# A change to a kernel

A Trainium2 kernel in raw Bass. Each change is traced through the code before it is run; then its result is given, and at the end why.

## The inputs

From the reference program:

~~~python
D_MODEL = 1024
BATCH = 1
SEQ = 512
DEPTH = 2
MEM_LEN = 256
EPS = 1e-6
N_EVEN = (DEPTH + 1) // 2
N_ODD = DEPTH // 2
HEAD_DIM = 64
SWA_Q_HEADS = (D_MODEL // 2) // HEAD_DIM
SWA_KV_HEADS = SWA_Q_HEADS // 4
WINDOW = 128
SWA_Q_COLS = SWA_Q_HEADS * HEAD_DIM
SWA_KV_COLS = SWA_KV_HEADS * HEAD_DIM
SWA_COLS = SWA_Q_COLS + 2 * SWA_KV_COLS
RWKV_HEADS = (D_MODEL // 2) // HEAD_DIM
RWKV_WIDTH = RWKV_HEADS * HEAD_DIM
RWKV_DECAY_RANK = 64
RWKV_A_RANK = 64
RWKV_GATE_RANK = 128
RWKV_COLS = 3 * RWKV_WIDTH + RWKV_DECAY_RANK + RWKV_A_RANK + RWKV_GATE_RANK
RWKV_LN_EPS = 64e-5
EVEN_IN_COLS = SWA_COLS + RWKV_COLS
EVEN_MIX_WIDTH = SWA_Q_COLS + RWKV_WIDTH
GLA_HEADS = 4
GLA_KEY_WIDTH = D_MODEL // 2
GLA_VAL_WIDTH = D_MODEL
GLA_DK = GLA_KEY_WIDTH // GLA_HEADS
GLA_DV = GLA_VAL_WIDTH // GLA_HEADS
GLA_GATE_RANK = 16
GLA_GATE_NORM = 16.0
GLA_CHUNK = 64
ODD_IN_COLS = 2 * GLA_KEY_WIDTH + 2 * GLA_VAL_WIDTH + GLA_GATE_RANK
XA_HEADS = 4
XA_HEAD_DIM = 128
~~~

The reference program's inputs, by name, type and shape:

~~~text
x: float32 [1, 512, 1024]
mem: float32 [1, 256, 1024]
norm_mix: float32 [2, 1024]
norm_xattn: float32 [2, 1024]
norm_moe: float32 [2, 1024]
norm_final: float32 [1024]
ev_w_in: float32 [1, 1024, 2560]
ev_sinks: float32 [1, 8]
ev_mu: float32 [1, 1792]
ev_w0: float32 [1, 512]
ev_w2: float32 [1, 64, 512]
ev_a0: float32 [1, 512]
ev_a2: float32 [1, 64, 512]
ev_g2: float32 [1, 128, 512]
ev_k_k: float32 [1, 512]
ev_k_a: float32 [1, 512]
ev_r_k: float32 [1, 8, 64]
ev_lnx_w: float32 [1, 512]
ev_lnx_b: float32 [1, 512]
ev_w_out: float32 [1, 1024, 1024]
od_w_in: float32 [1, 1024, 3088]
od_gate_up: float32 [1, 16, 512]
od_gate_b: float32 [1, 512]
od_onorm: float32 [1, 256]
od_w_out: float32 [1, 1024, 1024]
mem_norm: float32 [1024]
mem_wk: float32 [1024, 512]
mem_wv: float32 [1024, 512]
xa_wq: float32 [2, 1024, 512]
xa_wo: float32 [2, 512, 1024]
moe_w_group: float32 [2, 1024, 4]
moe_b_group: float32 [2, 4]
moe_w_expert: float32 [2, 1024, 32]
moe_b_expert: float32 [2, 32]
moe_w1: float32 [2, 32, 1024, 512]
moe_w3: float32 [2, 32, 1024, 512]
moe_w2: float32 [2, 32, 512, 1024]
~~~

## The kernel

This version passes the check below. Parts that the changes do not touch are left out, as marked.

~~~python
from contextlib import ExitStack
import concourse.bass as bass
from concourse import mybir
from concourse.alu_op_type import AluOpType as ALU
F32 = mybir.dt.float32
I32 = mybir.dt.int32
U32 = mybir.dt.uint32
ACT = mybir.ActivationFunctionType
AX = mybir.AxisListType
P = 128
SEQ, D, MEM = 512, 1024, 256
KD = D // P
TT = SEQ // P
MT = MEM // P
HD = 64
CH = 128
# ... lines 17 to 29 left out
PARAMS = {}
NPAR = 0
# ... lines 32 to 34 left out
    PARAMS[_name] = (NPAR, _n)
    NPAR += _n
LOADS = [("ev_q", 2), ("ev_kvx", 0), ("ev_r", 1), ("ev_k", 2), ("ev_v", 0), ("ev_o0", 1), ("ev_o1", 2),
# ... lines 38 to 57 left out
class Steps:
# ... lines 59 to 65 left out
    def then(self, ins):
        self.did(ins)
        self.settle()
    def enter(self, i, per):
        self.outer, self.per = self.base + self.n, per
        self.base, self.n = i * per + self.outer, 0
# ... lines 72 to 77 stand in the diff
        cursor = [16512]
        def sb(name, shape, dt=F32, at=None):
            size = 4
            for n in shape[1:]:
                size *= n
            if at is None:
                at = cursor[0]
                cursor[0] += -(-size // 32) * 32
            return nc.alloc_sbuf_tensor_at(name, shape, dt, offset=at, align_bytes=4)
        XT = sb("XT", [P, KD, SEQ])
        HT_AT = cursor[0]
        HT = sb("HT", [P, KD, SEQ])
        RING = cursor[0]
# ... lines 91 to 93 left out
        WORK = cursor[0]
        cursor[0] += 72 * KB
        ident = sb("ident", [P, P])
        ones = sb("ones", [P, P])
        pair = sb("pair", [P, P])
        tri = sb("tri", [P, 2, P])
        level = sb("level", [P, LEVELS, P])
# ... lines 101 to 107 stand in the diff
        assert cursor[0] <= nc.sbuf_usable_end, cursor[0]
        rs = sb("rs", [P, SEQ], at=WORK + 62 * KB)
# ... lines 110 to 116 stand in the diff
        Kt = sb("Kt", [P, 4, SEQ], at=WORK + 8 * KB)
        Vt = sb("Vt", [P, 4, SEQ], at=WORK + 16 * KB)
        KKt = sb("KKt", [P, 4, SEQ], at=WORK + 24 * KB)
        At = sb("At", [P, 4, SEQ], at=WORK + 32 * KB)
        SGt = sb("SGt", [P, 4, SEQ], at=WORK + 40 * KB)
        SO = sb("SO", [P, 4, SEQ], at=WORK + 48 * KB)
        X2 = sb("X2", [P, 2, SEQ], at=WORK + 56 * KB)
        shf = sb("shf", [P, 2, SEQ], at=WORK + 60 * KB)
        lora = sb("lora", [P, 2, SEQ], at=WORK + 64 * KB)
        S3 = RING + 48 * KB
        sqT = sb("sqT", [P, 4, SEQ], at=S3)
# ... lines 128 to 138 left out
        XI = [sb(f"XI{r}", [P, 4, CH], at=S3 + (32 + 8 * r) * KB) for r in range(2)]
        XJ = [sb(f"XJ{r}", [P, 4, CH], at=S3 + (34 + 8 * r) * KB) for r in range(2)]
        TL = [sb(f"TL{r}", [P, 4, CH], at=S3 + (36 + 8 * r) * KB) for r in range(2)]
        UL = [sb(f"UL{r}", [P, 4, CH], at=S3 + (38 + 8 * r) * KB) for r in range(2)]
# ... lines 143 to 165 left out
        og = sb("og", [P, KD, SEQ], at=WORK + 40 * KB)
        gup = sb("gup", [16, SEQ], at=WORK + 56 * KB)
        gdT = sb("gdT", [16, SEQ], at=WORK + 58 * KB)
        gz = sb("gz", [P, 4, SEQ], at=S3)
        ge = sb("ge", [P, 4, SEQ], at=S3 + 8 * KB)
        gqc = sb("gqc", [P, 4, CH], at=S3 + 16 * KB)
        gkc = sb("gkc", [P, 4, CH], at=S3 + 18 * KB)
        gkt = sb("gkt", [P, 512], at=S3 + 20 * KB)
        gat = sb("gat", [P, 4, CH], at=S3 + 22 * KB)
        gvc = sb("gvc", [P, D], at=S3 + 24 * KB)
        gcs = sb("gcs", [P, 4, CH], at=S3 + 28 * KB)
        gep = sb("gep", [P, 4, CH], at=S3 + 30 * KB)
        gem = sb("gem", [P, 4, CH], at=S3 + 32 * KB)
        gst = sb("gst", [P, 4, 256], at=S3 + 34 * KB)
# ... lines 180 to 186 stand in the diff
        memT = sb("memT", [P, KD, MEM], at=WORK + 8 * KB)
# ... lines 188 to 193 left out
        hk = sb("hk", [P, TT, D], at=WORK + 4 * KB)
# ... lines 195 to 247 left out
        ps = ctx.enter_context(nc.psum_tensor("ps", [P, 8, 512], F32))
# ... lines 249 to 266 left out
        def _(sp):
# ... lines 268 to 284 left out
            for h, name in enumerate(("ev_o0", "ev_o1")):
                w = a["ev_w_out"][0][:, 512 * h:512 * h + 512]
                dst = W8[dict(LOADS)[name]]
# ... lines 288 to 290 left out
            def load(name):
# ... lines 292 to 294 left out
                for dst, src in sources[name]:
                    if len(dst.shape) == 3 and len(src.shape) == 2:
                        src = src.rearrange("(k p) n -> p k n", p=P)
                    sp.dma_start(dst, src).then_inc(w_loaded[slot], 16)
            def experts(L, before):
# ... lines 300 to 303 left out
                with sp.Fori(0, trips) as i:
                    for b in range(2):
# ... lines 306 to 311 left out
                        sp.wait_ge(s["y_done"], n + (before + L + 1))
# ... lines 313 to 319 stand in the diff
                load(name)
# ... lines 321 to 325 left out
            dst = out[0].rearrange("(t p) d -> t p d", p=P)
            for t in range(TT):
                sp.wait_ge(s["f_taken"], t + 1)
                sp.dma_start(dst[t], osb[:, t, :]).then_inc(s["out_stored"], 16)
            sp.wait_ge(s["out_stored"], 16 * TT)
        @block.gpsimd
        def _(pool):
# ... lines 333 to 370 left out
            def odd():
                with pool.Fori(0, NCH) as c:
                    pool.wait_ge(s["proj_taken"], DONE["od_v1"][1])
                    pool.wait_ge(s["ck_s"], c + NCH)
                    g.tensor_copy(gvc[:, :], gv[:, bass.ds(c, 1), :].rearrange("p a d -> p (a d)")).then_inc(s["ck_vc"], 1)
            def moe(L, before):
                pool.wait_ge(s["h_ready"], 8 * (4 + 3 * L))
# ... lines 378 to 411 left out
        def _(act):
# ... lines 413 to 417 left out
            act.dma_start(xin[:, :, :], a["x"][0].rearrange("(t p) d -> p t d", p=P)).then_inc(s["x_in"], 16)
            for name, (c0, k) in PARAMS.items():
                src = a[name]
                while len(src.shape) > 1:
                    src = src.rearrange({2: "a b -> (a b)", 3: "a b c -> (a b c)"}[len(src.shape)])
                act.dma_start(prow[c0:c0 + k, :], src.rearrange("(r p) -> r p", p=P)).then_inc(s["par_in"], 16)
            act.dma_start(brow[0:1, 0:8], a["ev_sinks"]).then_inc(s["par_in"], 16)
            for L in range(2):
                o = 8 + NR * L
                act.dma_start(brow[0:1, o:o + NG], a["moe_b_group"][L:L + 1, :]).then_inc(s["par_in"], 16)
                act.dma_start(brow[0:1, o + NG:o + NR], a["moe_b_expert"][L:L + 1, :]).then_inc(s["par_in"], 16)
# ... lines 429 to 442 stand in the diff
                    src = ps[:, n["proj"] % 2, :]
                ins = sc.activation(dst, src, func, **k)
                if last:
# ... lines 446 to 453 stand in the diff
                take(skT[:, P:5 * P])
                take(sv[:, 1:5, :].rearrange("p t n -> p (t n)"))
                def swa_exp(b):
                    act.wait_ge(s["sm_max"], b + 1)
                    for h in range(8):
                        sc.activation(sp[:, h, :], sp[:, h, :], ACT.Exp, bias=snm[:, h:h + 1], accum_out=sden[:, h:h + 1])
                    sc.activation(ses, ses, ACT.Exp).then_inc(s["sm_exp"], 1)
# ... lines 461 to 468 left out
                for i, (dst, mu) in enumerate(zip(tiles, mus)):
                    take(dst, func=ACT.Copy, scale=omu[:, mu:mu + 1], last=False)
                    if i >= 2:
                        act.wait_ge(s["shifted"], i - 1)
                    take(shf[:, i % 2, :], func=ACT.Copy, scale=col("ev_mu", mu))
# ... lines 474 to 478 left out
                        swa_exp((i - 2) // 3)
# ... lines 480 to 494 stand in the diff
                    sc.activation(Ep[:, :, :], CS[:, :, :], ACT.Exp, scale=-DECAY)
                    sc.activation(Em[:, :, :], CS[:, :, :], ACT.Exp, scale=DECAY)
                    sc.activation(Epp[:, :, :], Dp[:, :, :], ACT.Exp, scale=-DECAY)
                    sc.activation(pc, mid, ACT.Exp, scale=-DECAY).then_inc(s["ck_exp"], 1)
# ... lines 499 to 503 left out
                    for l in range(LEVELS):
                        for r in range(2):
                            k = 2 * l + r
                            act.wait_ge(s["iv_u"], c * (2 * LEVELS) + (k + 1))
                            sc.activation((XI if l == 0 else UL)[r][:, :, :].rearrange("p j t -> p (j t)"), ps[:, r, :],
# ... lines 509 to 512 left out
                    sc.activation(Us[:, :, :, :].rearrange("p j r v -> p r j v"),
                                  ps[:, 0:2, 0:256].rearrange("p r (j v) -> p r j v", j=4), ACT.Copy).then_inc(s["u_in"], 1)
# ... lines 515 to 526 stand in the diff
                if L == 0:
                    act.dma_start(memin[:, :, :], a["mem"][0].rearrange("(t p) d -> p t d", p=P)).then_inc(s["mem_in"], 16)
                norm(XT, HT, SEQ)
                if L == 0:
# ... lines 531 to 533 left out
                    norm(memT, memN, MEM)
                    for j in range(4):
                        take(mkT[:, j, :], ps[:, n["proj"] % 2, 0:MEM])
# ... lines 537 to 541 left out
                for t in range(TT):
                    act.wait_ge(s["sm_max"], off + t + 1)
                    for h in range(4):
                        ins = sc.activation(xp[:, t % 2, h, :], ps[:, 4 + h // 2, MEM * (h % 2):MEM * (h % 2) + MEM], ACT.Exp,
                                            bias=snm[:, h:h + 1], scale=P ** -0.5, accum_out=sden[:, h:h + 1])
# ... lines 547 to 549 left out
                for h in range(4):
                    act.wait_ge(s["sm_pv"], 4 + 4 * L + h + 1)
# ... lines 552 to 560 stand in the diff
                for h in range(2):
                    for t in range(TT):
                        take(gv[:, t, 512 * h:512 * h + 512])
                take(gdT[:, :], ps[0:16, n["proj"] % 2, :])
                for j in range(4):
                    take(gl[:, j, :], func=ACT.Identity, bias=col("od_gate_b", j))
                act.wait_ge(s["proj_taken"], n["proj"])
                st.then(sc.activation(ge[:, :, :], gl[:, :, :], ACT.Abs))
# ... lines 569 to 575 stand in the diff
                    sc.activation(gem[:, :, :], gcs[:, :, :], ACT.Exp, scale=-1.0 / GATE_NORM)
                    sc.activation(pc, mid, ACT.Exp, scale=1.0 / GATE_NORM).then_inc(s["ck_exp"], 1)
                    act.wait_ge(s["ck_turned"], c + (4 * NCH + 2))
                    sc.activation(gkt[:, :], ps[:, 0, :], ACT.Copy).then_inc(s["ck_tok"], 1)
                    act.wait_ge(s["ck_y"], c + (NCH + 1))
                    sc.activation(HT[:, :, bass.ds(c * CH, CH)], ps[:, 2:4, :].rearrange("p b (k t) -> p (b k) t", k=4),
# ... lines 582 to 598 stand in the diff
                    act.wait_ge(s["h_taken"], TT * L + t + 1)
                    act.dma_start(hrows[t * P:t * P + P, :], hk[:, t, :]).then_inc(s["h_stored"], 16)
                act.wait_ge(s["plan_v"], PLAN_V * L + 1)
                sc.activation(gex[:, :, :], gex[:, :, :], ACT.Exp).then_inc(s["plan_a"], 1)
                act.wait_ge(s["plan_v"], PLAN_V * L + 2)
                sc.activation(ee[:, :], dv[:, :], ACT.Exp).then_inc(s["plan_a"], 1)
                act.wait_ge(s["plan_v"], PLAN_V * (L + 1))
                trips = act.value_load(nit[0:1, 0:1], min_val=1, max_val=NROW // BLK // 2)
                with act.Fori(0, trips) as i:
                    for b in range(2):
# ... lines 609 to 612 left out
                        sc.activation(sl[b][:, :, :], ps[:, 4 + b, :].rearrange("p (f c) -> p f c", f=4)[:, :, 0:BLK], ACT.Silu).then_inc(s["sl_in"], 1)
# ... lines 614 to 620 left out
                n["xt"] += 8
# ... lines 622 to 624 left out
            before = moe(0, 0) * 2
# ... lines 626 to 633 stand in the diff
        @block.tensor
        def _(pe):
            te = nc.tensor
            n = {"proj": 0, "norm": 0, "h": 0, "xt": 8}
            def mm(o, l, r, first=True, last=True):
                return te.matmul(o, l, r, start=first, stop=last)
# ... lines 640 to 656 stand in the diff
                        ins = mm(ps[:, 7, 0:width], ones[:, :], dst[:, k, :], k == 0, k == KD - 1)
                ins.then_inc(s["sum_ready"], 1)
                n["norm"] += 1
            def project(o, pairs, free=None):
                if n["proj"] >= 2:
                    pe.wait_ge(s["proj_taken"], n["proj"] - 1)
                for k, (l, r) in enumerate(pairs):
                    ins = mm(o, l, r, k == 0, k == len(pairs) - 1)
                n["proj"] += 1
# ... lines 666 to 672 left out
            def residual(tiles_of, count):
                for mt in range(KD):
                    if mt >= 2:
                        pe.wait_ge(s["xt_ready"], n["xt"] + mt - 1)
# ... lines 677 to 681 left out
            def even():
                norm(HT, SEQ)
                pe.wait_ge(s["h_ready"], 8)
# ... lines 685 to 689 left out
                pe.wait_ge(s["proj_taken"], n["proj"] - 1)
# ... lines 691 to 696 left out
                def scores(b):
                    pe.wait_ge(s["proj_taken"], 5 if b == 0 else 6)
# ... lines 699 to 737 left out
                pe.wait_ge(s["pre_a"], 1)
                for r in range(2):
                    q = slice(64 * r, 64 * r + 64)
# ... lines 741 to 747 stand in the diff
                    pe.wait_ge(s["ck_vc"], c + 1)
                    pe.wait_ge(s["ck_y_in"], c + 1)
                    for k, src in enumerate((AR[:, :, 0, :], BT[:, :, :], KT[:, :, :], VC[:, :, :])):
                        for j in range(4):
                            ins = te.transpose(ps[:, k, j * P:j * P + P], src[:, j, :], ident[:, :])
# ... lines 753 to 770 left out
                    for l in range(LEVELS):
                        for r in range(2):
# ... lines 773 to 776 left out
                            if l > 1:
                                pe.wait_ge(s["iv_x"], c * (2 * LEVELS - 2) + (k - 3))
                            for j in range(4):
                                o = ps[:, r, j * P:j * P + P]
                                if l == 0:
                                    ins = te.transpose(o, XJ[r][:, j, :], ident[:, :])
                                else:
                                    ins = mm(o, TL[r][:, j, :], XI[r][:, j, :])
# ... lines 785 to 787 left out
                        for r in range(2):
                            k = 2 * l + r
# ... lines 790 to 797 stand in the diff
                        for j in range(4):
                            h = 64 * (2 * j + r)
                            ins = mm(ps[64 * r:64 * r + 64, 7, j * P:j * P + P], TOK[:, 0, h:h + 64], XJ[r][:, j, :])
# ... lines 801 to 803 left out
                    for j in range(4):
                        for r in range(2):
                            h, rr = 64 * (2 * j + r), slice(64 * r, 64 * r + 64)
                            o = ps[:, r, j * HD:j * HD + HD]
                            mm(o, XJ[r][:, j, :], AKV[:, h:h + 64], True, False)
# ... lines 809 to 811 left out
                    for j in range(4):
                        for r in range(2):
                            h, rr = 64 * (2 * j + r), slice(64 * r, 64 * r + 64)
                            o = ps[rr, 4, j * P:j * P + P]
                            mm(o, Us[:, j, r, :], MA[:, j, r, 1, :], True, False)
                            mm(o, TOK[:, 3, h:h + 64], MK[:, j, r, 1, :], False, False)
                            ins = mm(o, Sn[rr, j, :], AR[rr, j, 1, :], False, True)
                    ins.then_inc(s["ck_y"], 1)
                    for j in range(4):
                        for r in range(2):
                            h, rr = 64 * (2 * j + r), slice(64 * r, 64 * r + 64)
                            o = ps[rr, 5, j * HD:j * HD + HD]
# ... lines 824 to 847 stand in the diff
            def cross(L):
                norm(HT, SEQ)
                if L == 0:
                    pe.wait_ge(s["mem_in"], 16)
                    for q in range(4):
                        for k in (2 * q, 2 * q + 1):
                            for t in range(MT):
                                o = 256 * (k % 2) + t * P
                                ins = te.transpose(ps[:, q, o:o + P], memin[:, t, k * P:k * P + P], ident[:, :])
                        ins.then_inc(s["mem_turned"], 1)
                    norm(memN, MEM)
                    pe.wait_ge(s["h_ready"], 8 * n["norm"])
# ... lines 860 to 865 left out
                pe.wait_ge(s["h_ready"], 8 * n["norm"])
# ... lines 867 to 870 left out
                pe.wait_ge(s["proj_taken"], n["proj"])
# ... lines 872 to 891 left out
            def odd():
                norm(HT, SEQ)
                pe.wait_ge(s["h_ready"], 8 * n["norm"])
# ... lines 895 to 905 left out
                pe.wait_ge(s["proj_taken"], n["proj"])
# ... lines 907 to 912 left out
                pe.wait_ge(s["proj_taken"], n["proj"])
                with pe.Fori(0, NCH) as c:
# ... lines 915 to 920 left out
                    for h in range(4):
                        ins = mm(ps[:, 1, h * P:h * P + P], gkc[:, h, :], gqc[:, h, :])
                    ins.then_inc(s["ck_mat"], 1)
                    pe.wait_ge(s["ck_masked"], c + (8 * NCH + 1))
                    for e in range(KD):
                        o = ps[:, 2 + e // 4, P * (e % 4):P * (e % 4) + P]
                        mm(o, gvc[:, e * P:e * P + P], gat[:, e // 2, :], True, False)
                        ins = mm(o, gsn[:, e // 2, P * (e % 2):P * (e % 2) + P], gqc[:, e // 2, :], False, True)
                    ins.then_inc(s["ck_y"], 1)
                    pe.wait_ge(s["ck_tok"], c + (4 * NCH + 1))
# ... lines 931 to 943 stand in the diff
                norm(HT, SEQ)
                pe.wait_ge(s["h_ready"], 8 * n["norm"])
                pe.wait_ge(s["wr_in"], 32 * (L + 1))
                for t in range(TT):
                    for k in range(KD):
                        ins = mm(ps[:, 4, 64 * t:64 * t + NR], HT[:, k, t * P:t * P + P], wr[:, k, :], k == 0, k == KD - 1)
# ... lines 950 to 1017 left out
            pe.wait_ge(s["h_ready"], 8 * n["norm"])
            for t in range(TT):
                if t >= 2:
                    pe.wait_ge(s["f_taken"], t - 1)
                for k in range(KD):
                    ins = te.transpose(ps[:, 2 * (t % 2) + k // 4, P * (k % 4):P * (k % 4) + P], HT[:, k, t * P:t * P + P], ident[:, :])
                ins.then_inc(s["f_turned"], 1)
        @block.vector
        def _(dve):
            st = Steps(dve, s["v_step"])
            ve = nc.vector
            n = {"norm": 0, "xt": 8}
# ... lines 1030 to 1044 stand in the diff
                for k in range(KD):
                    ve.scalar_tensor_tensor(dst[:, k, :], src[:, k, :], col(gain, first + k), rs[:, 0:width], ALU.mult, ALU.mult).then_inc(s["h_ready"], 1)
            def residual():
                for mt in range(KD):
                    dve.wait_ge(s["res_done"], n["res"] + mt + 1)
                    ve.tensor_tensor(XT[:, mt, :], ps[:, 2 + mt % 2, :], XT[:, mt, :], ALU.add).then_inc(s["xt_ready"], 1)
# ... lines 1051 to 1058 stand in the diff
                    st.then(ve.scalar_tensor_tensor(sp[:, :, :], ps[:, 4:8, :].rearrange("p b (h k) -> p (b h) k", h=2), HD ** -0.5,
                                                    bcast(smask[:, min(b, 1), :].unsqueeze(1), [P, 8, 2 * P]), ALU.mult, ALU.add))
                    st.then(ve.tensor_reduce(smx, sp[:, :, :], AX.X, ALU.max))
                    st.then(ve.tensor_tensor(smx, smx, bc[:, 0:8], ALU.max))
                    ve.tensor_scalar(snm, smx, -1.0, None, ALU.mult)
                    ve.tensor_tensor(ses, bc[:, 0:8], smx, ALU.subtract).then_inc(s["sm_max"], 1)
                    dve.wait_ge(s["sm_exp"], b + 1)
                    st.then(ve.tensor_tensor(sden, sden, ses, ALU.add))
                    st.then(ve.reciprocal(srec, sden))
                    ve.tensor_tensor(sp[:, :, :], sp[:, :, :], bcast(srec.unsqueeze(2), [P, 8, 2 * P]), ALU.mult).then_inc(s["sm_norm"], 1)
                tiles = [X2[:, 0, :], X2[:, 1, :]] + [t[:, j, :] for t in (Rt, Kt, Vt) for j in range(4)]
                for i, dst in enumerate(tiles):
                    dve.wait_ge(s["proj_taken"], 6 + i + 1)
                    ve.tensor_tensor(dst[:, 1:SEQ], dst[:, 1:SEQ], shf[:, i % 2, 0:SEQ - 1], ALU.add).then_inc(s["shifted"], 1)
# ... lines 1073 to 1085 stand in the diff
                tmp = HT[:, 0:4, :]
                for j in range(4):
                    ins = ve.tensor_scalar(tmp[:, j, :], At[:, j, :], col("ev_k_a", j), oka[:, j:j + 1], ALU.mult, ALU.add)
                st.then(ins)
                st.then(ve.tensor_tensor(Kt[:, :, :], Kt[:, :, :], tmp, ALU.mult))
                st.then(ve.tensor_tensor(At[:, :, :], At[:, :, :], KKt[:, :, :], ALU.mult))
                ve.memset(St[:, :, :], 0.0).then_inc(s["pre_v"], 1)
                dve.wait_ge(s["pre_v"], 2)
                dve.wait_ge(s["y_zeroed"], 16 * (NROW // (4 * P)))
                with dve.Fori(0, NCH) as c:
                    st.enter(c, 9 + 2 + 2 * (LEVELS - 1))
                    t = bass.ds(c * CH, CH)
                    for j in range(4):
                        ins = ve.tensor_tensor_scan(CS[:, j, :], ones[:, :], SGt[:, j, t], 0.0, ALU.mult, ALU.add)
# ... lines 1100 to 1102 left out
                    ve.tensor_tensor(Dp[:, :, :], CS[:, :, :], SGt[:, :, t], ALU.subtract).then_inc(s["ck_cs"], 1)
# ... lines 1104 to 1122 left out
                    for r in range(2):
                        st.then(masked(r, 0))
                        ve.tensor_tensor(XJ[r][:, :, :], XJ[r][:, :, :], bcast(ident[:, :].unsqueeze(1), [P, 4, CH]), ALU.add).then_inc(s["iv_tl"], 1)
                    for r in range(2):
                        masked(r, 1).then_inc(s["iv_tl"], 1)
                    for l in range(1, LEVELS):
# ... lines 1129 to 1132 left out
                        for r in range(2):
                            dve.wait_ge(s["iv_v"], c * (2 * LEVELS - 2) + (2 * l + r - 1))
                            if l == 1:
                                dve.wait_ge(s["iv_tl"], c * (2 * LEVELS) + (r + 1))
# ... lines 1137 to 1145 stand in the diff
                    st.then(ve.tensor_tensor(St[:, :, :], Sn[:, :, :], bcast(fc.unsqueeze(2), [P, 4, HD]), ALU.mult))
# ... lines 1147 to 1155 stand in the diff
                dve.wait_ge(s["post_p"], 2)
# ... lines 1157 to 1163 stand in the diff
                st.then(ins)
                st.then(ve.tensor_tensor(HT[:, 4:8, :], HT[:, 4:8, :], Vt[:, :, :], ALU.add))
                ve.tensor_tensor(HT[:, 4:8, :], ps[:, 0:4, :], HT[:, 4:8, :], ALU.mult).then_inc(s["post_v"], 1)
                residual()
            def cross(L):
                norm(XT, HT, SEQ, "norm_xattn", 8 * L)
                if L == 0:
                    norm(memT, memN, MEM, "mem_norm", 0)
                off = 4 * (L + 1)
                for t in range(TT):
# ... lines 1174 to 1177 left out
                    st.then(ve.reciprocal(srec[:, 0:4], sden[:, 0:4]))
                    ve.tensor_tensor(xp[:, t % 2, :, :], xp[:, t % 2, :, :], bcast(srec[:, 0:4].unsqueeze(2), [P, 4, MEM]), ALU.mult).then_inc(s["sm_norm"], 1)
                residual()
            def odd():
# ... lines 1182 to 1188 stand in the diff
                    st.enter(c, 5)
                    t = bass.ds(c * CH, CH)
                    for j in range(4):
                        ins = ve.tensor_tensor_scan(gcs[:, j, :], ones[:, :], gl[:, j, t], 0.0, ALU.mult, ALU.add)
# ... lines 1193 to 1204 left out
                    st.then(ve.tensor_tensor(gsn[:, :, :], ps[:, 4:6, :].rearrange("p b (h v) -> p (b h) v", h=2), gsn[:, :, :], ALU.add))
                    st.then(ve.tensor_tensor(gst[:, :, :], gsn[:, :, :], bcast(fc.unsqueeze(2), [P, 4, 256]), ALU.mult))
# ... lines 1207 to 1216 stand in the diff
                ve.tensor_tensor(HT[:, :, :], HT[:, :, :], og[:, :, :], ALU.mult).then_inc(s["post_v"], 1)
                residual()
            def moe(L, before):
                norm(XT, HT, SEQ, "norm_moe", 8 * L)
# ... lines 1221 to 1225 left out
                st.then(ve.tensor_tensor(lg[:, :, :], ps[:, 4, 0:256].rearrange("p (t n) -> p t n", t=TT)[:, :, 0:NR],
                                         bcast(bc[:, o:o + NR].unsqueeze(1), [P, TT, NR]), ALU.add))
# ... lines 1228 to 1254 left out
                ve.tensor_tensor(msk[:, :, :], oh[:, :, 0, :], oh[:, :, 1, :], ALU.add).then_inc(s["plan_v"], 1)
# ... lines 1256 to 1314 left out
                for t in range(TT):
                    st.then(ve.tensor_scalar(yg[2 * t][:, :], yg[2 * t][:, :], gate[:, t, 0:1], None, ALU.mult))
                    ve.scalar_tensor_tensor(yg[2 * t][:, :], yg[2 * t + 1][:, :], gate[:, t, 1:2], yg[2 * t][:, :], ALU.mult, ALU.add).then_inc(s["y_sum"], 1)
                for k in range(KD):
                    dve.wait_ge(s["y_turned"], KD * L + k + 1)
                    ve.tensor_tensor(XT[:, k, :], ps[:, k, :], XT[:, k, :], ALU.add).then_inc(s["xt_ready"], 1)
# ... lines 1321 to 1349 left out
~~~

## The check

Each version is built for the chip and then run in the instruction-level simulator with its race detector on. The run must end, and the outputs must be finite and agree with the reference within bounds. A version can fail by a data race, a semaphore race, a deadlock, NaN or inf, wrong values, a read of memory that it has not written, or a refusal by the build. The simulator fills memory that was never written with NaN and refuses most reads of bytes that still belong to an earlier tile. The race detector takes semaphore waits and drains, with what follows from them, as order. Queue order serves between TensorE's matmuls and transposes, except in the row-tile case below; on another engine it does not order a compute instruction's write after an earlier compute instruction's read, whatever the distance. It also counts as data races, when nothing orders them, two engines on one PSUM bank and 32-partition quadrant, reads included; two matmuls from different row tiles of one tiling mode into one bank and quadrant; and two Pool instructions in which different Q7 cores both read or both write the same 16 partitions, the cores being counted from each operand's start partition. A wait on an engine's compute instruction covers its earlier compute instructions. Most reads of SBUF or PSUM bytes last written under another tensor's name are refused, padding included.

## Change 1, to the kernel above

~~~diff
--- before.py
+++ after.py
@@ -72,6 +72,9 @@
     def leave(self, trips):
         assert self.n == self.per, (self.n, self.per)
         self.base, self.n = 0, self.outer + trips * self.per
+def halves(ap, l):
+    blocks = ap.rearrange("p (b h w) -> p b h w", h=2, w=1 << l)
+    return blocks[:, :, 0, :], blocks[:, :, 1, :]
 def trunk(nc, a, hrows, yrows, out):
     with ExitStack() as ctx:
         KB = 1024
@@ -101,7 +104,6 @@
         par = sb("par", [P, NPAR])
         omu = sb("omu", [P, 14])
         oka = sb("oka", [P, 4])
-        nwa = sb("nwa", [P, 8])
         bc = sb("bc", [P, 80])
         cst = sb("cst", [P, 2])
         small = sb("small", [P, 10, 8])
@@ -110,7 +112,7 @@
         def col(name, k):
             c = PARAMS[name][0] + k
             return par[:, c:c + 1]
-        xin = sb("xin", [P, TT, D], at=HT_AT)
+        xin = sb("xin", [P, TT, D], at=WORK + 8 * KB)
         prow = sb("prow", [NPAR, P], at=WORK)
         brow = sb("brow", [1, 80], at=WORK + KB)
         Rt = sb("Rt", [P, 4, SEQ], at=WORK)
@@ -180,7 +182,6 @@
         gsn = sb("gsn", [P, 4, 256], at=S3 + 38 * KB)
         gsq = sb("gsq", [P, KD, SEQ], at=WORK)
         grs = sb("grs", [P, 4, SEQ], at=WORK + 16 * KB)
-        ogs = sb("ogs", [P, KD, SEQ], at=S3)
         mkT = sb("mkT", [P, 4, MEM], at=WORK + 64 * KB)
         mv = sb("mv", [P, MT, 512], at=WORK + 68 * KB)
         memin = sb("memin", [P, MT, D], at=WORK)
@@ -313,7 +314,7 @@
                         sp.dma_start(W4[3 * b + 2], w2).then_inc(w2_in[b], 16)
                 return trips
             for i, (name, _) in enumerate(LOADS[:LAYER0_LOADS]):
-                if i == 3:
+                if i == 5:
                     sp.wait_ge(s["zeros"], 1)
                     for q in range(NROW // (4 * P)):
                         sp.dma_start(yrows[q * 4 * P:(q + 1) * 4 * P, :].rearrange("(p r) d -> p (r d)", p=P), W[5][:, :]).then_inc(s["y_zeroed"], 16)
@@ -429,14 +430,19 @@
             act.dma_start(lora[0:64, 0, :], a["ev_w2"][0]).then_inc(s["lora_in"], 16)
             act.dma_start(lora[64:128, 0, :], a["ev_a2"][0]).then_inc(s["lora_in"], 16)
             act.dma_start(lora[:, 1, :], a["ev_g2"][0]).then_inc(s["lora_in"], 16)
-            def norm(src, dst, width):
+            def norm(src, dst, width, early=False):
                 for q in range(4):
+                    if early:
+                        act.wait_ge(s["xt_ready"], n["xt"] - 6 + 2 * q)
                     sc.activation(dst[:, 2 * q:2 * q + 2, :], src[:, 2 * q:2 * q + 2, :], ACT.Square).then_inc(s["sq_ready"], 1)
-                act.wait_ge(s["h_ready"], 8 * n["norm"])
                 n["norm"] += 1
                 act.wait_ge(s["sum_ready"], n["norm"])
-                st.then(sc.activation(rs[:, 0:width], ps[:, 7, 0:width], ACT.Ln, bias=cst[:, 0:1], scale=1.0 / D))
-                sc.activation(rs[:, 0:width], rs[:, 0:width], ACT.Exp, scale=-0.5).then_inc(s["rstd_ready"], 1)
+                if n["norm"] > 1:
+                    act.wait_ge(s["h_ready"], 8 * (n["norm"] - 1))
+                inverse_root(rs[:, 0:width], ps[:, 7, 0:width], D, 0).then_inc(s["rstd_ready"], 1)
+            def inverse_root(dst, src, count, eps):
+                st.then(sc.activation(dst, src, ACT.Ln, bias=cst[:, eps:eps + 1], scale=1.0 / count))
+                return sc.activation(dst, dst, ACT.Exp, scale=-0.5)
             def take(dst, src=None, last=True, func=ACT.Copy, **k):
                 act.wait_ge(s["proj_done"], n["proj"] + 1)
                 if src is None:
@@ -446,8 +452,7 @@
                     ins.then_inc(s["proj_taken"], 1)
                     n["proj"] += 1
             def even():
-                act.wait_ge(s["xt_ready"], 8)
-                norm(XT, HT, SEQ)
+                norm(XT, HT, SEQ, early=True)
                 act.wait_ge(s["consts"], 1)
                 for j in range(4):
                     take(sqT[:, j, :])
@@ -480,15 +485,17 @@
                 swa_out(3)
                 act.wait_ge(s["shifted"], 14)
                 sc.activation(X2[0:64, 0, :], X2[0:64, 0, :], ACT.Tanh).then_inc(s["pre_a"], 1)
+                sc.activation(X2[:, 1, :], X2[:, 1, :], ACT.Sigmoid).then_inc(s["pre_a"], 1)
                 for j in range(8):
                     act.wait_ge(s["proj_done"], n["proj"] + 1)
                     dst = (SGt, At)[j // 4][:, j % 4, :]
-                    sc.activation(dst, ps[:, n["proj"] % 2, :], ACT.Exp, bias=nwa[:, j:j + 1], scale=-1.0).then_inc(s["proj_taken"], 1)
+                    sc.activation(dst, ps[:, n["proj"] % 2, :], ACT.Sigmoid, bias=col("ev_w0", j)).then_inc(s["proj_taken"], 1)
                     n["proj"] += 1
                 for j in range(4):
                     sc.activation(HT[:, j, :], Kt[:, j, :], ACT.Square, scale=col("ev_k_k", j)).then_inc(s["pre_a"], 1)
                 act.wait_ge(s["pre_v"], 1)
-                sc.activation(KKt[:, :, :], KKt[:, :, :], ACT.Sqrt).then_inc(s["pre_a"], 1)
+                st.then(sc.activation(KKt[:, :, :], KKt[:, :, :], ACT.Ln))
+                sc.activation(KKt[:, :, :], KKt[:, :, :], ACT.Exp, scale=-0.5).then_inc(s["pre_a"], 1)
                 act.wait_ge(s["y_zeroed"], 16 * (NROW // (4 * P)))
                 with act.Fori(0, NCH) as c:
                     act.wait_ge(s["ck_cs"], c + 1)
@@ -515,12 +522,10 @@
                     act.wait_ge(s["ck_y"], c + 1)
                     sc.activation(HT[:, 4:8, bass.ds(c * CH, CH)], ps[:, 4, :].rearrange("p (j t) -> p j t", j=4),
                                   ACT.Copy).then_inc(s["ck_y_in"], 1)
-                sc.activation(X2[:, 1, :], X2[:, 1, :], ACT.Exp, scale=-1.0).then_inc(s["post_a"], 1)
-                act.wait_ge(s["post_v"], 4)
+                act.wait_ge(s["post_v"], 3)
                 sc.activation(KKt[:, :, :], HT[:, 4:8, :], ACT.Square).then_inc(s["post_a"], 1)
                 act.wait_ge(s["post_p"], 4)
-                st.then(sc.activation(At[:, :, :], ps[:, 4:8, :], ACT.Ln, bias=cst[:, 1:2], scale=1.0 / HD))
-                sc.activation(At[:, :, :], At[:, :, :], ACT.Exp, scale=-0.5).then_inc(s["post_a"], 1)
+                inverse_root(At[:, :, :], ps[:, 4:8, :], HD, 1).then_inc(s["post_a"], 1)
                 n["xt"] += 8
             def cross(L):
                 act.wait_ge(s["xt_ready"], n["xt"])
@@ -552,9 +557,8 @@
                     sc.activation(xo[:, h, :], ps[:, 4 + h, :], ACT.Copy).then_inc(s["sm_out"], 1)
                 n["xt"] += 8
             def odd():
-                act.wait_ge(s["xt_ready"], n["xt"])
+                norm(XT, HT, SEQ, early=True)
                 act.dma_start(gup[:, :], a["od_gate_up"][0]).then_inc(s["gup_in"], 16)
-                norm(XT, HT, SEQ)
                 for t in (gq, gk):
                     for j in range(4):
                         take(t[:, j, :])
@@ -569,7 +573,7 @@
                 st.then(sc.activation(ge[:, :, :], ge[:, :, :], ACT.Exp, scale=-1.0))
                 sc.activation(ge[:, :, :], ge[:, :, :], ACT.Ln, bias=1.0).then_inc(s["pre_a"], 1)
                 for j in range(KD):
-                    take(og[:, j, :])
+                    take(og[:, j, :], func=ACT.Silu)
                 with act.Fori(0, NCH) as c:
                     act.wait_ge(s["ck_cs"], c + (NCH + 1))
                     sc.activation(gep[:, :, :], gcs[:, :, :], ACT.Exp, scale=1.0 / GATE_NORM)
@@ -582,17 +586,14 @@
                                   ACT.Copy).then_inc(s["ck_y_in"], 1)
                 act.wait_ge(s["ck_y_in"], 2 * NCH + 1)
                 act.wait_ge(s["ck_s"], 2 * NCH)
-                sc.activation(ogs[:, :, :], og[:, :, :], ACT.Exp, scale=-1.0).then_inc(s["post_a"], 1)
                 sc.activation(gsq[:, :, :], HT[:, :, :], ACT.Square).then_inc(s["post_a"], 1)
                 act.wait_ge(s["post_p"], 5)
-                st.then(sc.activation(grs[:, :, :], ps[:, 4:8, :], ACT.Ln, bias=cst[:, 0:1], scale=1.0 / 256))
-                sc.activation(grs[:, :, :], grs[:, :, :], ACT.Exp, scale=-0.5).then_inc(s["post_a"], 1)
+                inverse_root(grs[:, :, :], ps[:, 4:8, :], 256, 0).then_inc(s["post_a"], 1)
                 n["xt"] += 8
             def moe(L, before):
-                act.wait_ge(s["xt_ready"], n["xt"])
                 for o, k, w in ((0, NG, a["moe_w_group"]), (NG, NX, a["moe_w_expert"])):
                     act.dma_start(wr[:, :, o:o + k], w[L].rearrange("(k p) n -> p k n", p=P)).then_inc(s["wr_in"], 16)
-                norm(XT, HT, SEQ)
+                norm(XT, HT, SEQ, early=True)
                 for t in range(TT):
                     act.wait_ge(s["h_turned"], TT * L + t + 1)
                     sc.activation(hk[:, t, :].rearrange("p (b n) -> p b n", b=2), ps[:, 2 * (t % 2):2 * (t % 2) + 2, :], ACT.Copy).then_inc(s["h_taken"], 1)
@@ -626,8 +627,7 @@
             odd()
             cross(1)
             moe(1, before)
-            act.wait_ge(s["xt_ready"], n["xt"])
-            norm(XT, HT, SEQ)
+            norm(XT, HT, SEQ, early=True)
             for t in range(TT):
                 act.wait_ge(s["f_turned"], t + 1)
                 sc.activation(osb[:, t, :].rearrange("p (b n) -> p b n", b=2), ps[:, 2 * (t % 2):2 * (t % 2) + 2, :], ACT.Copy).then_inc(s["f_taken"], 1)
@@ -640,17 +640,18 @@
             for name in ("ck_turned", "hh_done", "y_done", "xg_turned"):
                 pe.sem_inc(s[name], 1)
             pe.wait_ge(s["consts"], 1)
-            pe.wait_ge(s["par_in"], 16 * (len(PARAMS) + 5))
-            te.transpose(ps[:, 7, 0:NPAR], prow[:, :], ident[0:NPAR, 0:NPAR]).then_inc(s["par_turned"], 1)
-            mm(ps[:, 6, 0:80], ones[0:1, :], brow[0:1, :]).then_inc(s["par_turned"], 1)
             pe.wait_ge(s["x_in"], 16)
             for k in range(KD):
-                if k == 6:
-                    pe.wait_ge(s["par_ready"], 1)
                 for t in range(TT):
                     ins = te.transpose(ps[:, k, t * P:t * P + P], xin[:, t, k * P:k * P + P], ident[:, :])
                 ins.then_inc(s["x_turned"], 1)
+            pe.wait_ge(s["xt_ready"], 2)
+            pe.wait_ge(s["par_in"], 16 * (len(PARAMS) + 5))
+            te.transpose(ps[:, 0, 0:NPAR], prow[:, :], ident[0:NPAR, 0:NPAR]).then_inc(s["par_turned"], 1)
+            mm(ps[:, 1, 0:80], ones[0:1, :], brow[0:1, :]).then_inc(s["par_turned"], 1)
             def norm(dst, width):
+                if n["norm"]:
+                    pe.wait_ge(s["rstd_ready"], n["norm"])
                 for q in range(4):
                     pe.wait_ge(s["sq_ready"], 4 * n["norm"] + q + 1)
                     for k in (2 * q, 2 * q + 1):
@@ -741,7 +742,7 @@
                     for j in range(4):
                         project(bank(), [(lora[q, 0, j * P:j * P + P], X2[q, 0, :])])
                 for j in range(4):
-                    pe.wait_ge(s["pre_a"], 2 + j)
+                    pe.wait_ge(s["pre_a"], 3 + j)
                     mm(ps[:, 4 + j, :], pair[:, :], HT[:, j, :]).then_inc(s["pre_p"], 1)
                 with pe.Fori(0, NCH) as c:
                     pe.wait_ge(s["ck_el"], c + 1)
@@ -790,8 +791,8 @@
                             pe.wait_ge(s["iv_ul"], c * (2 * LEVELS) + (k + 1))
                             for j in range(4):
                                 if l < LEVELS - 1:
-                                    mm(ps[:, 5 + r, j * P:j * P + P], XJ[r][:, j, :], UL[r][:, j, :])
-                                ins = mm(ps[:, (2, 4)[r], j * P:j * P + P], UL[r][:, j, :], XJ[r][:, j, :])
+                                    mm(ps[:, 5 + r, j * HD:j * HD + HD], XJ[r][:, j, :], halves(UL[r][:, j, :], l)[0])
+                                ins = mm(ps[:, (2, 4)[r], j * HD:j * HD + HD], UL[r][:, j, :], halves(XJ[r][:, j, :], l)[1])
                             ins.then_inc(s["iv_v"], 1)
                     for r in range(2):
                         pe.wait_ge(s["iv_x"], c * (2 * LEVELS - 2) + (2 * LEVELS - 3 + r))
@@ -824,24 +825,23 @@
                             mm(o, TOK[:, 1, h:h + 64], Us[:, j, r, :], True, False)
                             ins = mm(o, TOK[:, 2, h:h + 64], TOK[:, 3, h:h + 64], False, True)
                     ins.then_inc(s["ck_s"], 1)
-                pe.wait_ge(s["post_v"], 1)
                 pe.wait_ge(s["ck_y_in"], NCH + 1)
                 for j in range(4):
                     ins = mm(ps[:, j, :], lora[:, 1, j * P:j * P + P], X2[:, 1, :])
                 ins.then_inc(s["post_p"], 1)
-                pe.wait_ge(s["post_v"], 2)
+                pe.wait_ge(s["post_v"], 1)
                 for j in range(4):
                     ins = mm(ps[:, 4 + j, :], pair[:, :], KKt[:, j, :])
                 ins.then_inc(s["post_p"], 1)
-                pe.wait_ge(s["post_v"], 3)
+                pe.wait_ge(s["post_v"], 2)
                 for j in range(4):
                     ins = mm(ps[:, 4 + j, :], pair[:, :], HT[:, 4 + j, :])
                 ins.then_inc(s["post_p"], 1)
-                pe.wait_ge(s["post_a"], 2)
+                pe.wait_ge(s["post_a"], 1)
                 for j in range(4):
                     ins = mm(ps[:, 4 + j, :], pair[:, :], KKt[:, j, :])
                 ins.then_inc(s["post_p"], 1)
-                pe.wait_ge(s["post_v"], 5)
+                pe.wait_ge(s["post_v"], 4)
                 slots = [weights("ev_o0"), weights("ev_o1")]
                 residual(lambda mt: [(W8[slots[mt // 4]][:, k, P * (mt % 4):P * (mt % 4) + P],
                                       (SO if k < 4 else HT)[:, k, :]) for k in range(KD)], KD)
@@ -931,13 +931,13 @@
                     for h in range(4):
                         ins = mm(ps[:, 4 + h // 2, 256 * (h % 2):256 * (h % 2) + 256], gkt[:, h * P:h * P + P], gvc[:, 256 * h:256 * h + 256])
                     ins.then_inc(s["ck_s"], 1)
-                pe.wait_ge(s["post_a"], 5)
+                pe.wait_ge(s["post_a"], 3)
                 pe.wait_ge(s["gst_read"], 1)
                 for h in range(4):
                     for t in range(2):
                         ins = mm(ps[:, 4 + h, :], ones[:, :], gsq[:, 2 * h + t, :], t == 0, t == 1)
                 ins.then_inc(s["post_p"], 1)
-                pe.wait_ge(s["post_v"], 6)
+                pe.wait_ge(s["post_v"], 5)
                 slots = [weights("od_o0"), weights("od_o1")]
                 residual(lambda mt: [(W8[slots[mt // 4]][:, k, P * (mt % 4):P * (mt % 4) + P], HT[:, k, :]) for k in range(KD)], KD)
             def moe(L, before):
@@ -1030,15 +1030,14 @@
             def bcast(ap, shape):
                 return ap.broadcast_to(shape)
             ve.memset(W[5][:, :], 0.0).then_inc(s["zeros"], 1)
-            dve.wait_ge(s["par_turned"], 2)
-            st.then(ve.tensor_copy(par[:, :], ps[:, 7, 0:NPAR]))
-            st.then(ve.tensor_copy(bc[:, :], ps[:, 6, 0:80]))
-            ve.tensor_scalar(omu[:, :], par[:, PARAMS["ev_mu"][0]:PARAMS["ev_mu"][0] + 14], -1.0, 1.0, ALU.mult, ALU.add)
-            ve.tensor_scalar(oka[:, :], par[:, PARAMS["ev_k_a"][0]:PARAMS["ev_k_a"][0] + 4], -1.0, 1.0, ALU.mult, ALU.add)
-            ve.tensor_scalar(nwa[:, :], par[:, PARAMS["ev_w0"][0]:PARAMS["ev_w0"][0] + 8], -1.0, None, ALU.mult).then_inc(s["par_ready"], 1)
             for k in range(KD):
                 dve.wait_ge(s["x_turned"], k + 1)
                 ve.tensor_copy(XT[:, k, :], ps[:, k, :]).then_inc(s["xt_ready"], 1)
+            dve.wait_ge(s["par_turned"], 2)
+            st.then(ve.tensor_copy(par[:, :], ps[:, 0, 0:NPAR]))
+            st.then(ve.tensor_copy(bc[:, :], ps[:, 1, 0:80]))
+            ve.tensor_scalar(omu[:, :], par[:, PARAMS["ev_mu"][0]:PARAMS["ev_mu"][0] + 14], -1.0, 1.0, ALU.mult, ALU.add)
+            ve.tensor_scalar(oka[:, :], par[:, PARAMS["ev_k_a"][0]:PARAMS["ev_k_a"][0] + 4], -1.0, 1.0, ALU.mult, ALU.add).then_inc(s["par_ready"], 1)
             def norm(src, dst, width, gain, first):
                 n["norm"] += 1
                 dve.wait_ge(s["rstd_ready"], n["norm"])
@@ -1051,8 +1050,8 @@
                 n["res"] += 8
             n["res"] = 0
             def even():
+                dve.wait_ge(s["par_ready"], 1)
                 norm(XT, HT, SEQ, "norm_mix", 0)
-                dve.wait_ge(s["par_ready"], 1)
                 def softmax(b):
                     dve.wait_ge(s["sm_scored"], b + 1)
                     dve.wait_ge(s["sm_turned"], b)
@@ -1073,13 +1072,9 @@
                     if i >= 2 and (i - 2) % 3 == 0 and (i - 2) // 3 < 4:
                         softmax((i - 2) // 3)
                 dve.wait_ge(s["proj_taken"], 28)
-                for t in (SGt, At):
-                    st.then(ve.tensor_scalar(t[:, :, :], t[:, :, :], 1.0, None, ALU.add))
-                    st.then(ve.reciprocal(t[:, :, :], t[:, :, :]))
                 dve.wait_ge(s["pre_p"], 4)
                 ve.tensor_scalar(KKt[:, :, :], ps[:, 4:8, :], 1e-24, None, ALU.max).then_inc(s["pre_v"], 1)
-                dve.wait_ge(s["pre_a"], 6)
-                st.then(ve.reciprocal(KKt[:, :, :], KKt[:, :, :]))
+                dve.wait_ge(s["pre_a"], 7)
                 for j in range(4):
                     ins = ve.scalar_tensor_tensor(KKt[:, j, :], Kt[:, j, :], col("ev_k_k", j), KKt[:, j, :], ALU.mult, ALU.mult)
                 st.then(ins)
@@ -1137,9 +1132,12 @@
                                 dve.wait_ge(s["iv_ul"], c * (2 * LEVELS) + (r + 1))
                             else:
                                 dve.wait_ge(s["iv_x"], c * (2 * LEVELS - 2) + (2 * l + r - 3))
+                            w = 1 << l
                             if l + 1 < LEVELS:
-                                st.then(ve.tensor_tensor(XI[r][:, :, :], ps[:, 5 + r, :].rearrange("p (j t) -> p j t", j=4), XI[r][:, :, :], ALU.add))
-                            ve.tensor_tensor(XJ[r][:, :, :], ps[:, (2, 4)[r], :].rearrange("p (j t) -> p j t", j=4), XJ[r][:, :, :], ALU.add).then_inc(s["iv_x"], 1)
+                                o = halves(XI[r][:, :, :].rearrange("p j t -> p (j t)"), l)[0]
+                                st.then(ve.tensor_tensor(o, ps[:, 5 + r, 0:256].rearrange("p (b w) -> p b w", w=w), o, ALU.add))
+                            o = halves(XJ[r][:, :, :].rearrange("p j t -> p (j t)"), l)[1]
+                            ve.tensor_tensor(o, ps[:, (2, 4)[r], 0:256].rearrange("p (b w) -> p b w", w=w), o, ALU.add).then_inc(s["iv_x"], 1)
                     st.then(ve.tensor_copy(fc.unsqueeze(2), Ep[:, :, CH - 1:CH]))
                     dve.wait_ge(s["ck_s"], c + 1)
                     st.then(ve.tensor_tensor(Sn[:, :, :], ps[:, 5, 0:4 * HD].rearrange("p (j v) -> p j v", j=4), Sn[:, :, :], ALU.add))
@@ -1147,9 +1145,6 @@
                     while st.n < st.per:
                         st.then(ve.tensor_copy(mid, fc))
                     st.leave(NCH)
-                dve.wait_ge(s["post_a"], 1)
-                st.then(ve.tensor_scalar(X2[:, 1, :], X2[:, 1, :], 1.0, None, ALU.add))
-                ve.reciprocal(X2[:, 1, :], X2[:, 1, :]).then_inc(s["post_v"], 1)
                 for j in range(4):
                     ins = ve.scalar_tensor_tensor(KKt[:, j, :], Rt[:, j, :], col("ev_r_k", j), Kt[:, j, :], ALU.mult, ALU.mult)
                 ins.then_inc(s["post_v"], 1)
@@ -1157,7 +1152,7 @@
                 ve.tensor_tensor(Vt[:, :, :], ps[:, 4:8, :], Vt[:, :, :], ALU.mult).then_inc(s["post_v"], 1)
                 dve.wait_ge(s["post_p"], 3)
                 ve.scalar_tensor_tensor(HT[:, 4:8, :], ps[:, 4:8, :], -1.0 / HD, HT[:, 4:8, :], ALU.mult, ALU.add).then_inc(s["post_v"], 1)
-                dve.wait_ge(s["post_a"], 3)
+                dve.wait_ge(s["post_a"], 2)
                 st.then(ve.tensor_tensor(HT[:, 4:8, :], HT[:, 4:8, :], At[:, :, :], ALU.mult))
                 for j in range(4):
                     ins = ve.tensor_scalar(HT[:, 4 + j, :], HT[:, 4 + j, :], col("ev_lnx_w", j), col("ev_lnx_b", j), ALU.mult, ALU.add)
@@ -1182,7 +1177,7 @@
                 norm(XT, HT, SEQ, "norm_mix", 8)
                 dve.wait_ge(s["proj_taken"], 59)
                 st.then(ve.tensor_scalar(gz[:, :, :], gl[:, :, :], 0.0, None, ALU.min))
-                dve.wait_ge(s["pre_a"], 7)
+                dve.wait_ge(s["pre_a"], 8)
                 st.then(ve.tensor_tensor(gl[:, :, :], gz[:, :, :], ge[:, :, :], ALU.subtract))
                 st.then(ve.memset(gst[:, :, :], 0.0))
                 with dve.Fori(0, NCH) as c:
@@ -1207,10 +1202,6 @@
                     st.leave(NCH)
                 dve.sem_inc(s["gst_read"], 1)
                 dve.wait_ge(s["post_a"], 4)
-                st.then(ve.tensor_scalar(ogs[:, :, :], ogs[:, :, :], 1.0, None, ALU.add))
-                st.then(ve.reciprocal(ogs[:, :, :], ogs[:, :, :]))
-                st.then(ve.tensor_tensor(og[:, :, :], og[:, :, :], ogs[:, :, :], ALU.mult))
-                dve.wait_ge(s["post_a"], 6)
                 for k in range(KD):
                     ins = ve.scalar_tensor_tensor(HT[:, k, :], HT[:, k, :], col("od_onorm", k % 2), grs[:, k // 2, :], ALU.mult, ALU.mult)
                 st.then(ins)
~~~

### Trace

1. Hunks in diff order.
- `halves(ap, l)` is new: views of the 0 and 1 halves of each block of 2·2^l columns.
- `nwa` and `ogs` go; `xin` moves from `HT_AT` to `WORK + 8 * KB`.
- The zeroing DMAs from `W[5]` move from load 3 to load 5.
- Act `norm` gains `early`, with waits on `xt_ready` of n-6+2q; its `h_ready` wait moves after `sum_ready`. `inverse_root` is factored out.
- `even`, `odd`, `moe` and the final norm use `early=True`. Sigmoid, Silu and Ln/Exp replace Exp, Sqrt and reciprocals; `pre_a`, `post_a`, `post_v` are renumbered.
- PE: parameter turns move after the x transposes, from banks 7 and 6 to banks 0 and 1; `norm` waits on `rstd_ready`.
- PE and DVE inversion levels use 64 columns per j.
- DVE: x copies now come before parameter copies; the reciprocals go.

2. Space and the moved `xin`. It is 4·1024·4 = 16 KB, so WORK+8 to WORK+24 KB. `prow` (512 bytes a partition) and `brow` at WORK+1 KB lie below it, and `rs` at WORK+62 KB above. Its bytes later belong to `Kt` and `Vt`, first written by Act's `take`, behind `proj_done`, which PE raises after its transposes of `xin`. The same move frees HT, so the early Squares into HT cannot hit `xin`. Closed for SBUF.

3. Parameter turn. PE waits `xt_ready` 2 before writing banks 0 and 1. DVE has then copied `ps[:, 0, :]` and `ps[:, 1, :]`. DVE reads the parameters after `par_turned` 2. PE's next use of banks 0 and 1 is behind `h_ready` 8, which DVE raises after `dve.wait_ge(s["par_ready"], 1)`. No conflict there, and no cycle: PE's norm does not need `par_ready`.

4. Early norm, first call. With `n["xt"]` at 8 (Act's initial value is left out; PE and DVE print 8), the waits for q = 0, 1, 2, 3 are 2, 4, 6, 8. XT blocks 2q and 2q+1 are therefore ready before each Square. SBUF data is ordered.

Which bank receives the sums? PE writes `mm(ps[:, 7, 0:width], ones[:, :], dst[:, k, :], k == 0, k == KD - 1)`. Bank 7 also holds the eighth transposed block of x, from `te.transpose(ps[:, k, t * P:t * P + P], ...)` at k = 7. DVE reads it by `ve.tensor_copy(XT[:, k, :], ps[:, k, :])` at k = 7, which raises `xt_ready` to 8.

PE's first sum needs `sq_ready` 1. Act raises that after q = 0, which waited only for `xt_ready` 2. DVE may then still be at k = 2 to 6. Before the change Act waited for 8 here, so PE's sum came after DVE's copy of bank 7.

5. Can another wait in the new PE code order this? The waits between the transposes and the first sum are `xt_ready` 2, `par_in` and `sq_ready` 1. `par_in` is raised by Act's DMAs and says nothing of DVE. `if n["norm"]: pe.wait_ge(s["rstd_ready"], n["norm"])` is skipped, since `n["norm"]` is 0. `even` begins with `norm(HT, SEQ)` on PE. The top-level call site is in left-out lines; no printed line supplies the order.

So a PE write to bank 7, all four quadrants, is unordered with a DVE read of the same bank, and can destroy x block 7 before it is copied. The Trainium skill's PSUM page says a TensorE write and a VectorE read on one bank and quadrant at once raise a collision, without arbitration, so a semaphore is needed.

6. The same test at the other early norms. `moe` ends with DVE reading `ps[:, k, :]` for k = 0 to 7, raising `xt_ready` each time. `odd` after `moe(0)` and the final norm after `moe(1)` start early at the second of those eight. PE's `rstd_ready` wait names an earlier norm only. Thus the bank 7 read at k = 7 is exposed again, twice. After `cross`, `residual` uses `ps[:, 2 + mt % 2, :]`, so `moe`'s early norm does not meet DVE in bank 7. HT there: the printed `cross` code gives no residual operands (left out), so whether PE still reads HT is not judged.

7. Later norm order. Act now waits for `h_ready` 8·(norm-1) before writing `rs`, for norm > 1; DVE's earlier reads of `rs` are behind that count. PE's next bank 7 write waits for the earlier `rstd_ready`, raised after Act's Ln read of bank 7. Those two replaced waits hold.

8. Counts. `pre_a`: Tanh 1, Sigmoid 2, Squares 3 to 6, Exp on KKt 7, odd 8; PE waits 1 and 3+j, DVE 7 and 8. `post_v`: KKt 1, Vt 2, HT centred 3, gated 4, odd 5; the waits are PE 1, 2, 4, 5 and Act 3. `post_a`: 1, 2, then odd 3, 4; PE waits 1 and 3, DVE 2 and 4. All agree. `X2[:, 1, :]` is sigmoid at `pre_a` 2, covered by PE's waits of 3 and more.

9. Inversion. At l = 1, w = 2: `halves` of 128 columns gives 32 blocks of 2, or 64 columns; four j fill 256. On DVE the 512 columns give 128 blocks, and `ps[..., 0:256]` in w = 2 also gives 128. At l = 6, w = 64: one block per j, 4 and 4. XI is the transpose of XJ (made at l = 0), so updates fall in half 0 of one and half 1 of the other if XJ is upper triangular; the masks are left out. `st.then` counts in the loop are unchanged.

10. Zeroing at load 5: Act and DVE still wait `y_zeroed` before the chunk loop. The location of `W[5]` and the slot waits are left out, so nothing is concluded there.

11. Weighing. The bank 7 conflict of steps 4 and 5 is met first, in the opening norm, on a path with no ordering semaphore, and recurs at two later norms. Wrong values would follow from it, but the race detector should report it beforehand. The forecast is a data race between PE's first sum matmul and DVE's copy of `ps[:, 7, :]`.

Verdict before the run: it fails with a data race (chance of passing: 5 in 100).

### Result

The version failed with a data race.

~~~text
PsumBankConflict: PSUM bank conflict (core 0): PE WRITE(ps) and the earlier DVE READ(ps) both use PSUM bank 7, partitions 0-31, and nothing orders them: the earlier instruction is DVE instruction #9 and engine PE is only synchronized with DVE instructions through #3.
Prior Instruction I-3979 : DVE TensorCopy wait:S[x_turned]>=8 out=[dt.float32@XT_49_set+3584:[[4096, 128], [1, 512]]] in=[dt.float32@ps_set+3584:[[4096, 128], [1, 512]]]  update:S[xt_ready]++1
Current Instruction I-1640 :  PE Matmult wait:S[sq_ready]>=1 out=[dt.float32@ps_set+3584:[[4096, 128], [1, 512]]] in=[dt.float32@HT_50_set:[[4096, 128], [1, 512]], dt.float32@ones_58_set:[[128, 128], [1, 128]]] start_tensor_calc=True stop_tensor_calc=False tile_size=(128, 128) tile_position=(0, 0) 
~~~

## Trying a fix

Steps 4 and 5 found this: PE's Matmult on `sq_ready` 1 is the bank 7 sum, and DVE instruction #9, on `x_turned` 8, is the k = 7 copy; PE knows DVE only through #3. The same norm wait also mends step 6's places.

~~~diff
--- before.py
+++ after.py
@@ -653,6 +653,6 @@
                 if n["norm"]:
                     pe.wait_ge(s["rstd_ready"], n["norm"])
+                pe.wait_ge(s["sq_ready"], 4 * n["norm"] + 4)
                 for q in range(4):
-                    pe.wait_ge(s["sq_ready"], 4 * n["norm"] + q + 1)
                     for k in (2 * q, 2 * q + 1):
                         ins = mm(ps[:, 7, 0:width], ones[:, :], dst[:, k, :], k == 0, k == KD - 1)
~~~

Act raises the fourth `sq_ready` of an early norm only after its `xt_ready` wait of n["xt"], so every sum follows DVE's read of bank 7. Act's Squares wait for no sum of their norm, so no cycle arises, and they stay early. The main risk is a hidden fault: `moe` now issues its `wr` DMAs without the former `xt_ready` wait, and where `wr` lies is left out. The narrowed inversion is a smaller risk. Chance of passing: 77 in 100.

The patched version passed the check.

The run confirms that the patched version passes the check; it was not run on a chip. The patch cures the fault but adds more order than needed: in all norms, the sums of the first three pairs of blocks now also wait for Act's last Square, so their overlap with the Squares is given up. The early Squares stay. The forecast's doubts about `wr` and the inversion produced no failure; no run tested either alone.

## Why change 1 failed

The rule that decides the case is that two engines may not be on one PSUM bank and quadrant unordered; the message and the Trainium skill's PSUM page both give it.

Before the change Act waited for `xt_ready` 8 before any Square, so even the first `sq_ready` implied DVE's copy of bank 7. That one wait ordered PE's sums as well, though it stood on another engine.

A chip would be exposed: the page says the hardware does not arbitrate and raises `PSUM_COLLISION`, with wrong reads; the sum could also overwrite block 7 before its copy.

The trace in hindsight. The forecast was right. Steps 4 and 5 decided it: they name the two instructions, the bank and the waits that fail to order them. Step 6's recurrence in `odd` after `moe(0)` and in the final norm was not seen failing, since the run stopped at the first norm. The patched version's wait sits in PE's shared `norm` and counts `sq_ready`, so it covers those norms too, without PE's own `n["xt"]`. It does rest on Act's `n["xt"]`, whose start value is left out. The counts in steps 8 and 9 hold. Steps 6, 9 and 10 left HT reuse, the masks and `W[5]` open; the patched version's pass showed no fault there.

To carry over. When a wait for all blocks is split into waits per block so that work starts early, check each consumer further down that relied on the full wait, above all a matmul that writes a PSUM bank from which another engine has still to copy the last block.
